# A change to a kernel

A Trainium2 kernel in Tile. Each change is traced through the code before it is run; then its result is given, and at the end why.

## The inputs

From the reference program:

~~~python
D_MODEL = 1024
BATCH = 1
SEQ = 256
DEPTH = 2
MLA_HEADS = 8
MLA_NOPE_DIM = 64
MLA_ROPE_DIM = 32
MLA_V_DIM = 64
MLA_Q_RANK = 384
MLA_KV_RANK = 256
MLA_QK_DIM = MLA_NOPE_DIM + MLA_ROPE_DIM
MOBA_HEADS = 8
MOBA_HEAD_DIM = 64
MOBA_WIDTH = MOBA_HEADS * MOBA_HEAD_DIM
MOBA_BLOCK = 256
MOBA_TOPK = 3
MOBA_Q_CHUNK = 16
CONV_CH = 512
CONV_WIDTH = 31
D_FF = 2816
FFN_CONV_WIDTH = 3
ATTN_Q_BLOCK = 128
ROPE_THETA = 10000.0
NORM_EPS = 1e-6
N_BRANCH = 3
D_IN = MLA_Q_RANK + MLA_KV_RANK + MLA_ROPE_DIM + 3 * MOBA_WIDTH + 2 * CONV_CH + N_BRANCH * D_MODEL
kernel_name = 'hybrid_mla_moba_conformer_convffn_adaln'
~~~

The reference program's inputs, by name, type and shape:

~~~text
x: float32 [1, 256, 1024]
c: float32 [1, 1024]
positions: int32 [1, 256]
w_mod: float32 [2, 1024, 6144]
b_mod: float32 [2, 6144]
mix_norm_g: float32 [2, 1024]
w_in: float32 [2, 1024, 6304]
mla_q_norm_g: float32 [2, 384]
w_uq: float32 [2, 384, 768]
mla_kv_norm_g: float32 [2, 256]
w_ukv: float32 [2, 256, 1024]
mla_qn_nope_g: float32 [2, 64]
mla_qn_rope_g: float32 [2, 32]
mla_kn_nope_g: float32 [2, 64]
mla_kn_rope_g: float32 [2, 32]
w_mla_o: float32 [2, 512, 1024]
moba_qn_g: float32 [2, 64]
moba_kn_g: float32 [2, 64]
w_moba_o: float32 [2, 512, 1024]
conv_dw_w: float32 [2, 31, 512]
conv_dw_b: float32 [2, 512]
conv_ln_g: float32 [2, 512]
conv_ln_b: float32 [2, 512]
w_conv_pw2: float32 [2, 512, 1024]
b_conv_pw2: float32 [2, 1024]
w_out: float32 [2, 1024, 1024]
ffn_norm_g: float32 [2, 1024]
w_up: float32 [2, 1024, 5632]
ffn_dw_w: float32 [2, 3, 5632]
ffn_dw_b: float32 [2, 5632]
w_down: float32 [2, 2816, 1024]
~~~

## The kernel

This version passes the check below. Parts that the changes do not touch are left out, as marked.

~~~python
import math
from contextlib import ExitStack
import concourse.bass as bass
import concourse.tile as tile
from concourse import mybir
from concourse._compat import with_exitstack
from concourse.masks import make_causal_mask, make_identity
F32 = mybir.dt.float32
F32R = mybir.dt.float32r
BF16 = mybir.dt.bfloat16
I32 = mybir.dt.int32
AF = mybir.ActivationFunctionType
ALU = mybir.AluOpType
AX = mybir.AxisListType
P = 128
S = 256
NB = 2
D = 1024
KD = 8
L = 2
H = 8
NF = 22
EPS = 1e-6
MASKED = -1e30
MAGIC = 12582912.0
COLS = {}
# ... lines 27 to 34 left out
NCOL = _o
def _two_pi_parts():
    parts, rest = [], 2.0 * math.pi
    for _ in range(4):
        e = math.floor(math.log2(rest))
        q = 2.0 ** (e - 11)
        p = math.floor(rest / q) * q
        parts.append(p)
        rest -= p
    return parts
@with_exitstack
def trunk_kernel(ctx, tc, xT, crow, ccol, pos, invf, modb_d, cols_d, grow_d, wm0, wm, win1, wv,
                 wci, wgc, wgab, wuq, wukv, wo3, wout, wup, wdn, out):
    nc = tc.nc
    te, ac, ve, gp, sy = nc.tensor, nc.scalar, nc.vector, nc.gpsimd, nc.sync
    cst = ctx.enter_context(tc.tile_pool(name="cst", bufs=1))
    per = ctx.enter_context(tc.tile_pool(name="per", bufs=1))
    wk = ctx.enter_context(tc.tile_pool(name="wk", bufs=2))
    psp = ctx.enter_context(tc.tile_pool(name="psp", bufs=4, space=bass.MemoryType.PSUM))
    uid = [0]
    def nm(s):
        uid[0] += 1
        return f"{s}_{uid[0]}"
    def psa():
        return psp.tile([P, 512], F32, tag="psa", name=nm("psa"), bufs=5)
    def psb():
        return psp.tile([P, 512], F32, tag="psb", name=nm("psb"), bufs=3)
    def e1():
        return wk.tile([P, S], F32, tag="e1", name=nm("e1"), bufs=6)
    def mq(n=D):
        return wk.tile([P, n], F32, tag="mq", name=nm("mq"), bufs=4)
    def ma(n=768):
        return wk.tile([P, n], F32, tag="ma", name=nm("ma"), bufs=4)
    def b2():
        return wk.tile([P, 512], F32, tag="b2", name=nm("b2"), bufs=3)
    def small(n, tag="sm", bufs=12):
        return wk.tile([P, n], F32, tag=tag, name=nm(tag), bufs=bufs)
    def wload(src, n):
        t = wk.tile([P, 2048], F32, tag="raw", name=nm("raw"), bufs=3)
        sy.dma_start(t[:, :n], src)
        return t
    hi_tags = [("whi", 4)]
    lo_tags = [("wlo", 3)]
    turn = [0]
    def split(raw):
        n = raw.shape[1]
        turn[0] += 1
        th, nh = hi_tags[turn[0] % len(hi_tags)]
        tl, nl = lo_tags[turn[0] % len(lo_tags)]
        hi = wk.tile([P, 1024], F32R, tag=th, name=nm("whi"), bufs=nh)
        lo = wk.tile([P, 1024], F32R, tag=tl, name=nm("wlo"), bufs=nl)
        ac.activation(hi[:, :n], raw, AF.Copy)
        ve.tensor_tensor(lo[:, :n], raw, hi[:, :n].bitcast(F32), op=ALU.subtract)
        return hi, lo
    def split2(raw, n, c):
        per_piece = max(1, 1024 // c)
        res = []
        for k0 in range(0, n, per_piece):
            kn = min(per_piece, n - k0)
            hi, lo = split(raw[:, k0 * c:(k0 + kn) * c])
            for k in range(kn):
                res.append((hi[:, k * c:(k + 1) * c], lo[:, k * c:(k + 1) * c]))
        return res
    def mm3(o, a, b, start, stop):
        te.matmul(o, a[0], b[0], start=start, stop=False)
        te.matmul(o, a[0], b[1], start=False, stop=False)
        te.matmul(o, a[1], b[0], start=False, stop=stop)
    ident = cst.tile([P, P], F32, name="ident")
    make_identity(nc, ident)
    identb = cst.tile([P, P], BF16, name="identb")
    make_identity(nc, identb)
    maskb = cst.tile([P, P], BF16, name="maskb")
    make_causal_mask(nc, maskb, MASKED)
    ones = cst.tile([P, 1], F32, name="ones")
    ve.memset(ones, 1.0)
    mean_w = cst.tile([P, P], F32, name="mean_w")
    ve.memset(mean_w, 1.0 / 512.0)
    mhalf = cst.tile([P, 24], F32, name="mhalf")
    ve.memset(mhalf, -0.5)
    x = per.tile([P, KD, S], F32, name="x")
# ... lines 115 to 118 left out
    cc = per.tile([P, KD], F32, name="cc")
    sy.dma_start(cc, ccol)
    modb = per.tile([P, L, 48], F32, name="modb")
    sy.dma_start(modb, modb_d)
    col, grow = {}, {}
    def load_cols(l):
        t = wk.tile([P, NCOL], F32, tag="col", name=nm("col"), bufs=1)
        sy.dma_start(t, cols_d[l])
        col[l] = t
        t = wk.tile([P, 192], F32, tag="grow", name=nm("grow"), bufs=1)
        sy.dma_start(t, grow_d[l])
        grow[l] = t
    load_cols(0)
    posi = per.tile([P, NB], I32, name="posi")
    sy.dma_start(posi, pos)
    invt = per.tile([P, 48], F32, name="invt")
    sy.dma_start(invt, invf)
    def cv(l, name):
        a, b = COLS[name]
        return col[l][:, a:b]
    def silu_inplace(dst, src, n, th):
        ac.activation(th, src, AF.Tanh, scale=0.5)
        ve.scalar_tensor_tensor(dst, th, 1.0, src, op0=ALU.add, op1=ALU.mult)
        ve.tensor_scalar(dst, dst, 0.5, None, op0=ALU.mult)
    cact = per.tile([P, KD], F32, name="cact")
# ... lines 144 to 147 left out
    mod = [per.tile([P, 48], F32, name=f"mod{l}") for l in range(L)]
    def mod_first(k):
        raw = wload(wm0[k], 2048)
        acc = small(2, "m0", 4)
        for i in range(2):
            junk = mq()
            ve.scalar_tensor_tensor(junk, raw[:, i * D:(i + 1) * D], 1.0, ca_row,
                                    op0=ALU.mult, op1=ALU.mult, accum_out=acc[:, i:i + 1])
            ve.tensor_tensor(mod[0][:, i * 8 + k:i * 8 + k + 1], acc[:, i:i + 1],
                             modb[:, 0, i * 8 + k:i * 8 + k + 1], op=ALU.add)
# ... lines 158 to 169 left out
        pt = psa()
# ... lines 171 to 177 left out
    def mod_rounds(*rounds):
        for l, r in rounds:
            yield from mod_round(l, r)
    def step(gen, n=1):
        for _ in range(n):
            next(gen, None)
    posf = per.tile([P, NB], F32, name="posf")
    ve.tensor_copy(posf, posi)
    trig = per.tile([P, 2, 96], F32, name="trig")
    def make_trig():
        ang = e1()[:, 0:192]
        for i in range(2):
            for b in range(NB):
                ve.tensor_scalar(ang[:, i * 96 + b * 48:i * 96 + b * 48 + 48], invt, posf[:, b:b + 1], None,
                                 op0=ALU.mult)
        kk = e1()[:, 0:192]
        kh = e1()[:, 0:192]
        for i in range(2):
            ve.tensor_scalar(kk[:, i * 96:i * 96 + 96], ang[:, i * 96:i * 96 + 96], 1.0 / (2.0 * math.pi),
                             0.25 * i, op0=ALU.mult, op1=ALU.add)
        ve.tensor_scalar(kk, kk, MAGIC, None, op0=ALU.add)
        ve.tensor_scalar(kk, kk, -MAGIC, None, op0=ALU.add)
        ve.tensor_scalar(kh, kk, 1.0 / 2048.0, None, op0=ALU.mult)
        ve.tensor_scalar(kh, kh, MAGIC, None, op0=ALU.add)
        ve.tensor_scalar(kh, kh, -MAGIC, None, op0=ALU.add)
        ve.tensor_scalar(kh, kh, 2048.0, None, op0=ALU.mult)
        ve.tensor_tensor(kk, kk, kh, op=ALU.subtract)
        c1, c2, c3, c4 = _two_pi_parts()
        for kt, c in ((kh, c1), (kk, c1), (kh, c2), (kk, c2), (kh, c3), (kk, c3), (kh, c4)):
            ve.scalar_tensor_tensor(ang, kt, -c, ang, op0=ALU.mult, op1=ALU.add)
        ve.tensor_scalar(ang[:, 96:192], ang[:, 96:192], math.pi / 2.0, None, op0=ALU.add)
        ve.tensor_scalar(ang, ang, 3.1415925, -3.1415925, op0=ALU.min, op1=ALU.max)
        ac.activation(trig.rearrange("p a b -> p (a b)"), ang, AF.Sin)
    cs2a = per.tile([P, 2, NB, 32], F32, name="cs2a")
    cs2b = per.tile([P, 2, NB, 64], F32, name="cs2b")
    def make_bases():
        tv = trig.rearrange("p i (b f) -> p i b f", b=NB)
        for dst, lo, w in ((cs2a, 0, 16), (cs2b, 16, 32)):
            sn = tv[:, 0, :, lo:lo + w]
            cs = tv[:, 1, :, lo:lo + w]
            ve.tensor_copy(dst[:, 0, :, 0:w], cs)
            ve.tensor_copy(dst[:, 0, :, w:2 * w], cs)
            ve.tensor_copy(dst[:, 1, :, 0:w], sn)
            ve.tensor_scalar(dst[:, 1, :, w:2 * w], sn, -1.0, None, op0=ALU.mult)
    def make_tables(l):
        ta = wk.tile([P, 2, NB, 2, 32], F32, tag="ta", name=nm("ta"), bufs=1)
        tb = wk.tile([P, 2, NB, 2, 64], F32, tag="tb", name=nm("tb"), bufs=1)
        for t, base, g, w in ((ta, cs2a, grow[l][:, 0:64], 32), (tb, cs2b, grow[l][:, 64:192], 64)):
            for i in range(2):
                for qk in range(2):
                    ve.tensor_tensor(t[:, i, :, qk, :], base[:, i, :, :],
                                     g[:, qk * w:(qk + 1) * w].unsqueeze(1).to_broadcast([P, NB, w]),
                                     op=ALU.mult)
        return ta, tb
    def rstd_of(ssum, n, scale):
        r = small(n, "rs", 8)
        ve.tensor_scalar(r, ssum, scale, EPS, op0=ALU.mult, op1=ALU.add)
        gp.tensor_tensor(r, r, mhalf[:, :n], op=ALU.pow)
        return r
    def sq_sums(srcs):
        st = psb()
        n = len(srcs)
        for k, src in enumerate(srcs):
            sq = e1()
            ac.activation(sq, src, AF.Square)
            for b in range(NB):
                te.matmul(st[:, b:b + 1], sq[:, b * P:(b + 1) * P], ones,
                          start=(k == 0 and b == 0), stop=(k == n - 1 and b == 1))
        return st[:, 0:NB]
    def bcast_rows(r):
        bc = psb()
        for b in range(NB):
            te.matmul(bc[:, b * P:(b + 1) * P], r[:, b:b + 1].to_broadcast([P, P]), ident,
                      start=True, stop=True)
        return bc[:, 0:S]
    def norm_stats():
        return bcast_rows(rstd_of(sq_sums([x[:, k, :] for k in range(KD)]), NB, 1.0 / D))
    def norm_tile(k, bc, gs, sh, hh, hl):
        t = e1()
        ve.scalar_tensor_tensor(t, x[:, k, :], gs, bc, op0=ALU.mult, op1=ALU.mult)
        ac.activation(hh[:, k, :], t, AF.Identity, bias=sh)
        ve.scalar_tensor_tensor(hl[:, k, :], t, sh, hh[:, k, :].bitcast(F32), op0=ALU.add, op1=ALU.subtract)
    def mod_gain(l, part, gname, lo=0, hi=8):
        t = small(hi - lo, "gs", 12)
        ve.scalar_tensor_tensor(t, mod[l][:, part * 8 + lo:part * 8 + hi], 1.0, cv(l, gname)[:, lo:hi],
                                op0=ALU.add, op1=ALU.mult)
        return t
    def new_h():
        hh = wk.tile([P, KD, S], F32R, tag="hh", name=nm("hh"), bufs=1)
        hl = wk.tile([P, KD, S], F32R, tag="hl", name=nm("hl"), bufs=1)
        return hh, hl
    def rope(dst1, dst2, a, b, w):
        ve.tensor_tensor(dst1, a[..., 0:w], b[..., w:2 * w], op=ALU.add)
        ve.tensor_tensor(dst2, a[..., w:2 * w], b[..., 0:w], op=ALU.add)
    def attn4(qT, kT, kdim, v, vd, scale, scq, oth, otl, oslot):
# ... lines 273 to 297 left out
        slots = []
        for h in range(4):
            pr = wk.tile([P, 384], F32, tag="p", name=nm("p"), bufs=3)
# ... lines 301 to 306 left out
            while len(slots) >= 4:
# ... lines 308 to 311 left out
                pt = wk.tile([P, 512], F32, tag="pT", name=nm("pT"), bufs=3)
# ... lines 313 to 334 left out
    def layer(l):
# ... lines 336 to 339 left out
        if l == 0:
            bcs = e1()
            ve.tensor_copy(bcs, bc)
            bc = bcs
        hh, hl = new_h()
        if l == 1:
            gs1 = mod_gain(l, 1, "mix_g")
        pq = [psb() for _ in range(2)]
        pkv = psb()
        pqk = [[psa() for _ in range(2)] for _ in range(2)]
        for k in range(KD):
# ... lines 351 to 357 left out
            w1 = split(raw[:, 0:672])
            w2 = split(raw[:, 672:1696])
            st, sp = (k == 0), (k == KD - 1)
            for b in range(NB):
                a = (hh[:, k, b * P:(b + 1) * P], hl[:, k, b * P:(b + 1) * P])
                mm3(pq[b][:, 0:416], a, [w[:, 0:416] for w in w1], st, sp)
                mm3(pkv[:, b * S:(b + 1) * S], a, [w[:, 416:672] for w in w1], st and b == 0, sp and b == 1)
                for i in range(2):
                    mm3(pqk[b][i], a, [w[:, i * 512:(i + 1) * 512] for w in w2], st, sp)
# ... lines 367 to 370 left out
        mods = mod_rounds((0, 1), (0, 2)) if l == 0 else mod_rounds((1, 2))
        qlh = wk.tile([P, 4, S], F32R, tag="lh0", name=nm("qlh"), bufs=1)
        qll = wk.tile([P, 4, S], F32R, tag="lh1", name=nm("qll"), bufs=1)
        klt = wk.tile([P, 4, S], F32R, tag="lh2", name=nm("klt"), bufs=1)
        klh, kll = klt[:, 0:2, :], klt[:, 2:4, :]
        lats = []
        lrs = []
        krs = []
        for b in range(NB):
            lat = ma(640)
            ac.activation(lat[:, 0:384], pq[b][:, 0:384], AF.Copy)
            ac.activation(lat[:, 384:640], pkv[:, b * S:(b + 1) * S], AF.Copy)
            kr = small(128, "kr", 2)
            ac.activation(kr[:, 96:128], pq[b][:, 384:416], AF.Copy)
            krs.append(kr)
            lss = small(3, "lss", 2)
            jk = b2()
            for i, (src, n) in enumerate(((lat[:, 0:384], 384), (lat[:, 384:640], 256), (kr[:, 96:128], 32))):
                ac.activation(jk[:, 0:n], src, AF.Square, scale=n ** -0.5, accum_out=lss[:, i:i + 1])
            lrs.append(rstd_of(lss, 3, 1.0))
            lats.append(lat)
        for g0, n, gname, dh, dl, off in ((0, 3, "q_g", qlh, qll, 0), (0, 2, "kv_g", klh, kll, 384)):
            for c in range(n):
                pt = psb()
                for b in range(NB):
                    te.transpose(pt[:, b * P:(b + 1) * P], lats[b][:, off + c * P:off + (c + 1) * P], ident)
                gcol = cv(l, gname)[:, c:c + 1]
                ac.activation(dh[:, c, :], pt[:, 0:S], AF.Identity, scale=gcol)
                ve.scalar_tensor_tensor(dl[:, c, :], pt[:, 0:S], gcol, dh[:, c, :].bitcast(F32),
                                        op0=ALU.mult, op1=ALU.subtract)
        qks = []
        for b in range(NB):
            t = mq()
            for i in range(2):
                ac.activation(t[:, i * 512:(i + 1) * 512], pqk[b][i], AF.Copy)
            qks.append(t)
        pv = [psb() for _ in range(2)]
        for u in range(2):
            raw = wload(wv[l, u], 2048)
            for kk, w in enumerate(split2(raw, 4, 512)):
                k = 4 * u + kk
                for b in range(NB):
                    mm3(pv[b], (hh[:, k, b * P:(b + 1) * P], hl[:, k, b * P:(b + 1) * P]), w, k == 0, k == KD - 1)
        vb = wk.tile([P, NB, 512], F32, tag="vb", name=nm("vb"), bufs=1)
        for b in range(NB):
            ac.activation(vb[:, b, :], pv[b], AF.Copy)
        qa = []
        kvs = []
        wq = split2(wload(wuq[l, :, 0:1536], 1536), 2, 768) + split2(wload(wuq[l, :, 1536:2304], 768), 1, 768)
        for b in range(NB):
            t = ma()
            for i in range(2):
                pp = psb()
                for k in range(3):
                    mm3(pp[:, 0:384], (qlh[:, k, b * P:(b + 1) * P], qll[:, k, b * P:(b + 1) * P]),
                        [w[:, i * 384:(i + 1) * 384] for w in wq[k]], k == 0, k == 2)
                ac.activation(t[:, i * 384:(i + 1) * 384], pp[:, 0:384], AF.Copy, scale=lrs[b][:, 0:1])
            qa.append(t)
        wkv = split2(wload(wukv[l], 2048), 2, 1024)
        for b in range(NB):
            t = wk.tile([P, H, P], F32, tag="kv", name=nm("kv"), bufs=2)
            tf = t.rearrange("p h c -> p (h c)")
            for i in range(2):
                pp = psb()
                for k in range(2):
                    mm3(pp, (klh[:, k, b * P:(b + 1) * P], kll[:, k, b * P:(b + 1) * P]),
                        [w[:, i * 512:(i + 1) * 512] for w in wkv[k]], k == 0, k == 1)
                ac.activation(tf[:, i * 512:(i + 1) * 512], pp, AF.Copy, scale=lrs[b][:, 1:2])
            kvs.append(t)
        qTb = wk.tile([P, 4, S], F32, tag="qkT", name=nm("qTb"), bufs=3)
        kTb = wk.tile([P, 4, S], F32, tag="qkT", name=nm("kTb"), bufs=3)
        scb = []
        for b in range(NB):
            sq = mq()
            ac.activation(sq, qks[b], AF.Square)
            ss = small(16, "ss", 2)
            ve.tensor_reduce(ss, sq.rearrange("p (g d) -> p g d", d=64), axis=AX.X, op=ALU.add)
            rr = rstd_of(ss, 16, 1.0 / 64.0)
            sc = small(8, "scb", 4)
            ve.tensor_scalar(sc, rr[:, 0:8], 64 ** -0.5, None, op0=ALU.mult)
            scb.append(sc)
            ra = qks[b]
            rb = mq()
            for t, i in ((rb, 1), (ra, 0)):
                for qk in range(2):
                    ve.tensor_tensor(t[:, qk * 512:(qk + 1) * 512].rearrange("p (h d) -> p h d", h=H),
# ... lines 457 to 463 left out
            for i, dst in ((0, qTb), (1, kTb)):
                pt = psa()
                for c in range(4):
                    te.transpose(pt[:, c * P:(c + 1) * P], ra[:, i * 512 + c * P:i * 512 + (c + 1) * P], ident)
                ac.activation(dst[:, :, b * P:(b + 1) * P], pt.rearrange("p (c t) -> p c t", c=4), AF.Copy)
        oah = wk.tile([P, 4, S], F32R, tag="oah", name=nm("oah"), bufs=1)
        oal = wk.tile([P, 4, S], F32R, tag="oal", name=nm("oal"), bufs=1)
        obh = wk.tile([P, 4, S], F32R, tag="obh", name=nm("obh"), bufs=1)
        obl = wk.tile([P, 4, S], F32R, tag="obl", name=nm("obl"), bufs=1)
        for g in range(2):
            attn4(lambda h: qTb[64 * g:64 * g + 64, h, :], lambda h: kTb[64 * g:64 * g + 64, h, :], 64,
                  lambda h, kb: vb[:, kb, (2 * h + g) * 64:(2 * h + g + 1) * 64], 64, None,
                  [scb[b][:, g::2] for b in range(NB)], obh, obl, 2 * g)
        gk = small(1, "gk", 2)
        ve.memset(gk, 1.0)
        ve.tensor_tensor(gk[0:64, :], cv(l, "nq_g")[0:64, :], cv(l, "nk_g")[0:64, :], op=ALU.mult)
        kfs = []
        for b in range(NB):
            q3 = qa[b].rearrange("p (h c) -> p h c", h=H)
            sq = ma()
            ac.activation(sq, qa[b], AF.Square)
            s3 = sq.rearrange("p (h c) -> p h c", h=H)
# ... lines 486 to 512 left out
            rope(kr[:, 0:16], kr[:, 16:32], kr[:, 32:64], kr[:, 64:96], 16)
            ve.tensor_copy(kf[:, :, 64:96], kr[:, 0:32].unsqueeze(1).to_broadcast([P, H, 32]))
            kfs.append(kf)
        for g in range(2):
            qT = wk.tile([P, 4, S], F32, tag="qkT", name=nm("qT"), bufs=3)
            kT = wk.tile([P, 4, S], F32, tag="qkT", name=nm("kT"), bufs=3)
            for b in range(NB):
                q3 = qa[b].rearrange("p (h c) -> p h c", h=H)
                for src, dst, sc in ((q3, qT, 1.0), (kfs[b], kT, gk[0:96, :])):
                    pt = psa()
                    for h in range(4):
                        te.transpose(pt[0:96, h * P:(h + 1) * P], src[:, 4 * g + h, :], ident)
                    ac.activation(dst[0:96, :, b * P:(b + 1) * P], pt[0:96, :].rearrange("p (h t) -> p h t", h=4),
                                  AF.Copy, scale=sc)
            attn4(lambda h: qT[0:96, h, :], lambda h: kT[0:96, h, :], 96,
                  lambda h, kb, g=g: kvs[kb][:, 4 * g + h, 64:128], 64, 96 ** -0.5, None, oah, oal, 2 * g)
        upad = wk.tile([P, 4, S + 30], F32, tag="lh0", name=nm("upad"), bufs=1)
        ve.memset(upad[:, :, 0:30], 0.0)
        cacc = wk.tile([P, 4, S], F32, tag="lh2", name=nm("cacc"), bufs=1)
        cw = wk.tile([P, 124], F32, tag="cw", name=nm("cw"), bufs=1)
        ve.tensor_scalar(cw, cv(l, "cdw_w"), 0.5, None, op0=ALU.mult)
        for j in range(4):
            pp = psb()
            for k, w in enumerate(split2(wload(wci[l, j], 2048), 8, 256)):
                for i in range(2):
                    mm3(pp[:, i * S:(i + 1) * S], [t[:, i * P:(i + 1) * P] for t in w],
                        (hh[:, k, :], hl[:, k, :]), k == 0 and i == 0, k == KD - 1 and i == 1)
            step(mods)
            th = e1()
            ac.activation(th, pp[:, S:2 * S], AF.Tanh, scale=0.5)
            ve.scalar_tensor_tensor(upad[:, j, 30:30 + S], th, 1.0, pp[:, 0:S], op0=ALU.add, op1=ALU.mult)
        thc = wk.tile([P, KD, S], F32, tag="thc", name=nm("thc"), bufs=1)
        for u in range(4):
            pp = psb()
            for k, w in enumerate(split2(wload(wgc[l, u], 2048), 8, 256)):
                for i in range(2):
                    mm3(pp[:, i * S:(i + 1) * S], [t[:, i * P:(i + 1) * P] for t in w],
                        (hh[:, k, :], hl[:, k, :]), k == 0 and i == 0, k == KD - 1 and i == 1)
            ac.activation(thc[:, 2 * u:2 * u + 2, :].rearrange("p c t -> p (c t)"), pp, AF.Tanh, scale=0.5)
            step(mods)
        for j in range(4):
            aj = cacc[:, j, :]
            ve.tensor_scalar(aj, upad[:, j, 0:S], cw[:, j * 31:j * 31 + 1], cv(l, "cdw_b")[:, j:j + 1],
                             op0=ALU.mult, op1=ALU.add)
            for t in range(1, 31):
                ve.scalar_tensor_tensor(aj, upad[:, j, t:t + S], cw[:, j * 31 + t:j * 31 + t + 1], aj,
                                        op0=ALU.mult, op1=ALU.add)
        mean = psb()
        for j in range(4):
            te.matmul(mean[:, 0:S], mean_w, cacc[:, j, :], start=(j == 0), stop=(j == 3))
        for j in range(4):
            ve.tensor_tensor(cacc[:, j, :], cacc[:, j, :], mean[:, 0:S], op=ALU.subtract)
        cbc = bcast_rows(rstd_of(sq_sums([cacc[:, j, :] for j in range(4)]), NB, 1.0 / 512.0))
        hg = small(8, "hg", 2)
        ve.tensor_scalar(hg[:, 0:4], cv(l, "ln_g"), 0.5, None, op0=ALU.mult)
        ve.tensor_scalar(hg[:, 4:8], cv(l, "ln_b"), 0.5, None, op0=ALU.mult)
        uh = wk.tile([P, 4, S], F32R, tag="lh0", name=nm("uh"), bufs=1)
        ul = wk.tile([P, 4, S], F32R, tag="lh1", name=nm("ul"), bufs=1)
        for j in range(4):
            y = e1()
            ve.tensor_tensor(y, cacc[:, j, :], cbc, op=ALU.mult)
            th = e1()
            ac.activation(th, y, AF.Tanh, scale=hg[:, j:j + 1], bias=hg[:, 4 + j:5 + j])
            z = e1()
            ac.activation(z, y, AF.Identity, scale=cv(l, "ln_g")[:, j:j + 1], bias=cv(l, "ln_b")[:, j:j + 1])
            ve.scalar_tensor_tensor(z, th, 1.0, z, op0=ALU.add, op1=ALU.mult)
            ac.activation(uh[:, j, :], z, AF.Copy)
            ve.tensor_tensor(ul[:, j, :], z, uh[:, j, :].bitcast(F32), op=ALU.subtract)
        g1h = small(8, "g1h", 2)
        ve.tensor_scalar(g1h, mod[l][:, 16:24], 0.5, None, op0=ALU.mult)
# ... lines 583 to 585 left out
        def project(j):
            if not acc:
                acc.extend(psa() for _ in range(4))
            if j % 2 == 0:
                wor[:] = split2(wload(wout[l, j // 2], 2048), 2, 1024)
            for n in range(KD):
                mm3(acc[n // 2][:, (n % 2) * S:(n % 2 + 1) * S], [t[:, n * P:(n + 1) * P] for t in wor[j % 2]],
                    merged[j], j == 0 and n % 2 == 0, j == KD - 1 and n % 2 == 1)
        brs = ((oah, oal), (obh, obl), (uh, ul))
        for j in range(KD):
            pg = psb()
            for k, w in enumerate(split2(wload(wgab[l, j], 2048), 8, 256)):
                for i in range(2):
                    mm3(pg[:, i * S:(i + 1) * S], [t[:, i * P:(i + 1) * P] for t in w],
                        (hh[:, k, :], hl[:, k, :]), k == 0 and i == 0, k == KD - 1 and i == 1)
            thg = b2()
            ac.activation(thg, pg, AF.Tanh, scale=0.5)
            wo = split2(wload(wo3[l, j], 1536), 3, 512)
            pab = psb()
# ... lines 605 to 616 left out
            mh = wk.tile([P, S], F32R, tag="mh", name=nm("mh"), bufs=3)
            ml = wk.tile([P, S], F32R, tag="ml", name=nm("ml"), bufs=3)
# ... lines 619 to 624 left out
        project(KD - 1)
        step(mods, 16)
        for n in range(KD):
            ve.scalar_tensor_tensor(x[:, n, :], acc[n // 2][:, (n % 2) * S:(n % 2 + 1) * S], g1h[:, n:n + 1],
                                    x[:, n, :], op0=ALU.mult, op1=ALU.add)
        gs2 = mod_gain(l, 4, "ffn_g")
        bc = norm_stats()
        hh, hl = new_h()
        for k in range(KD):
            norm_tile(k, bc, gs2[:, k:k + 1], mod[l][:, 24 + k:25 + k], hh, hl)
        fw = wk.tile([P, 3, 44], F32, tag="fw", name=nm("fw"), bufs=1)
        fb = wk.tile([P, 44], F32, tag="fb", name=nm("fb"), bufs=1)
# ... lines 637 to 643 left out
        mods = mod_rounds((1, 0), (1, 1)) if l == 0 else iter(())
        def down(j):
            if not acc2:
                acc2.extend(psa() for _ in range(4))
            w = split2(wload(wdn[l, j], 1024), 1, 1024)[0]
            for n in range(KD):
                mm3(acc2[n // 2][:, (n % 2) * S:(n % 2 + 1) * S], [t[:, n * P:(n + 1) * P] for t in w],
                    acts[j], j == 0 and n % 2 == 0, j == NF - 1 and n % 2 == 1)
        hi_tags[:] = [("whi", 4), ("mq", 4)]
        lo_tags[:] = [("wlo", 3), ("qkT", 3)]
        for j in range(NF):
            pp = psb()
            for k, w in enumerate(split2(wload(wup[l, j], 2048), 8, 256)):
                for i in range(2):
# ... lines 658 to 673 left out
            mh = wk.tile([P, S], F32R, tag="mh", name=nm("mh"), bufs=3)
            ml = wk.tile([P, S], F32R, tag="ml", name=nm("ml"), bufs=3)
# ... lines 676 to 682 left out
        hi_tags[:] = [("whi", 4)]
        lo_tags[:] = [("wlo", 3)]
        for n in range(KD):
            ve.scalar_tensor_tensor(x[:, n, :], acc2[n // 2][:, (n % 2) * S:(n % 2 + 1) * S],
# ... lines 687 to 691 left out
def _layouts(x, c, positions, w_mod, b_mod, mix_norm_g, w_in, mla_q_norm_g, w_uq, mla_kv_norm_g, w_ukv,
# ... lines 693 to 696 left out
    def colz(v):
        return v.reshape(L, -1, P).transpose(0, 2, 1)
    def kp(w):
        return w.reshape(L, -1, P, w.shape[-1])
    def units(w, n):
        k = w.shape[1] // P
        return w.reshape(L, k, P, -1, n).transpose(0, 3, 2, 1, 4).reshape(L, -1, P, k * n)
# ... lines 704 to 713 left out
    cols = np.concatenate([parts[n] for n in COLS], axis=2)
    grow = np.concatenate([mla_qn_rope_g, mla_kn_rope_g, moba_qn_g, moba_kn_g], axis=1)
    inv = [1.0 / (np.float32(10000.0) ** (np.arange(0, d, 2, dtype=np.float32) / np.float32(d))) for d in (32, 64)]
    gates = w_in[:, :, 3232:].reshape(L, D, 3, KD, P)
    ci = w_in[:, :, 2208:3232].reshape(L, D, 2, 4, P)
    moba_o = w_moba_o.reshape(L, 4, 2, 64, D).transpose(0, 2, 1, 3, 4).reshape(L, 512, D)
    o3 = np.stack([w_mla_o, moba_o, w_conv_pw2], axis=1).reshape(L, 3, 4, P, KD, P)
    ab = w_up.reshape(L, D, 2, NF, P)
    a = {
# ... lines 723 to 729 left out
        "grow": np.broadcast_to(grow[:, None, :], (L, P, 192)),
        "wm0": w_mod[0, :, 0:2048].reshape(D, 2, KD, P).transpose(2, 3, 1, 0).reshape(KD, P, 2048),
        "wm": w_mod.reshape(L, KD, P, 3, 2048).transpose(0, 3, 1, 2, 4),
        "win1": kp(np.concatenate([w_in[:, :, 0:384], w_in[:, :, 640:672], w_in[:, :, 384:640], w_in[:, :, 672:1696]], axis=2)),
        "wv": w_in[:, :, 1696:2208].reshape(L, 2, 4, P, 512).transpose(0, 1, 3, 2, 4).reshape(L, 2, P, 2048),
        "wci": units(ci.transpose(0, 1, 3, 2, 4).reshape(L, D, D), 256),
        "wgc": units(gates[:, :, 2].reshape(L, D, D), 256),
        "wgab": units(gates[:, :, 0:2].transpose(0, 1, 3, 2, 4).reshape(L, D, 2 * D), 256),
        "wuq": w_uq.reshape(L, 3, P, 768).transpose(0, 2, 1, 3).reshape(L, P, 2304),
        "wukv": w_ukv.reshape(L, 2, P, D).transpose(0, 2, 1, 3).reshape(L, P, 2 * D),
# ... lines 740 to 743 left out
    }
    return {k: np.ascontiguousarray(v) for k, v in a.items()}
_ORDER = ["xT", "crow", "ccol", "pos", "invf", "modb", "cols", "grow", "wm0", "wm", "win1", "wv", "wci", "wgc", "wgab",
          "wuq", "wukv", "wo3", "wout", "wup", "wdn"]
def kernel(**inputs):
    import numpy as _np
    import concourse.bacc as _bacc
    from concourse.bass_utils import run_bass_kernel_spmd as _run
    laid = _layouts(**{k: _np.asarray(v) for k, v in inputs.items()})
    nc = _bacc.Bacc("TRN2", target_bir_lowering=False, num_devices=1)
    arrays, args = {}, []
    for n in _ORDER:
        arrays[f"in_{n}"] = laid[n]
        args.append(nc.dram_tensor(f"in_{n}", laid[n].shape, mybir.dt.from_np(laid[n].dtype),
                                   kind="ExternalInput").ap())
    o = nc.dram_tensor("out_0_dram", (P, KD, S), F32, kind="ExternalOutput").ap()
    with tile.TileContext(nc) as tc:
        trunk_kernel(tc, *args, o)
    r = _run(nc, [arrays], core_ids=[0])
    got = r.results[0]["out_0_dram"]
    return _np.ascontiguousarray(got.transpose(2, 1, 0)).reshape(1, S, D)
~~~

## The check

Each version is built for the chip and then run in the instruction-level simulator with its race detector on. The run must end, and the outputs must be finite and agree with the reference within bounds. A version can fail by a data race, a semaphore race, a deadlock, NaN or inf, wrong values, a read of memory that it has not written, or a refusal by the build. The simulator fills memory that was never written with NaN and refuses most reads of bytes that still belong to an earlier tile. Tile gives a tile its slot at its first write; tiles of one tag take their slots in the order in which the code first writes them, while other ready work may be reordered; a deadlock over slots is found when the kernel is built.

## Change 1, to the kernel above

~~~diff
--- before.py
+++ after.py
@@ -43,8 +43,8 @@
         rest -= p
     return parts
 @with_exitstack
-def trunk_kernel(ctx, tc, xT, crow, ccol, pos, invf, modb_d, cols_d, grow_d, wm0, wm, win1, wv,
-                 wci, wgc, wgab, wuq, wukv, wo3, wout, wup, wdn, out):
+def trunk_kernel(ctx, tc, xT, crow, ccol, pos, invf, modb_d, cols_d, grow_d, wm0, wm, win1, wqkv,
+                  wgc, wgab, wuq, wukv, wo3, wout, wup, wdn, out):
     nc = tc.nc
     te, ac, ve, gp, sy = nc.tensor, nc.scalar, nc.vector, nc.gpsimd, nc.sync
     cst = ctx.enter_context(tc.tile_pool(name="cst", bufs=1))
@@ -62,7 +62,7 @@
     def e1():
         return wk.tile([P, S], F32, tag="e1", name=nm("e1"), bufs=6)
     def mq(n=D):
-        return wk.tile([P, n], F32, tag="mq", name=nm("mq"), bufs=4)
+        return wk.tile([P, n], F32, tag="mq", name=nm("mq"), bufs=3)
     def ma(n=768):
         return wk.tile([P, n], F32, tag="ma", name=nm("ma"), bufs=4)
     def b2():
@@ -344,9 +344,15 @@
         hh, hl = new_h()
         if l == 1:
             gs1 = mod_gain(l, 1, "mix_g")
+        def rows(pp, w, k, b, start, stop):
+            mm3(pp, (hh[:, k, b * P:(b + 1) * P], hl[:, k, b * P:(b + 1) * P]), w, start, stop)
+        def cols2(pp, w, k, first, last):
+            for i in range(2):
+                mm3(pp[:, i * S:(i + 1) * S], [t[:, i * P:(i + 1) * P] for t in w],
+                    (hh[:, k, :], hl[:, k, :]), first and i == 0, last and i == 1)
         pq = [psb() for _ in range(2)]
         pkv = psb()
-        pqk = [[psa() for _ in range(2)] for _ in range(2)]
+        pci = [psa() for _ in range(4)]
         for k in range(KD):
             if l == 0:
                 mod_first(k)
@@ -359,11 +365,10 @@
             w2 = split(raw[:, 672:1696])
             st, sp = (k == 0), (k == KD - 1)
             for b in range(NB):
-                a = (hh[:, k, b * P:(b + 1) * P], hl[:, k, b * P:(b + 1) * P])
-                mm3(pq[b][:, 0:416], a, [w[:, 0:416] for w in w1], st, sp)
-                mm3(pkv[:, b * S:(b + 1) * S], a, [w[:, 416:672] for w in w1], st and b == 0, sp and b == 1)
-                for i in range(2):
-                    mm3(pqk[b][i], a, [w[:, i * 512:(i + 1) * 512] for w in w2], st, sp)
+                rows(pq[b][:, 0:416], [w[:, 0:416] for w in w1], k, b, st, sp)
+                rows(pkv[:, b * S:(b + 1) * S], [w[:, 416:672] for w in w1], k, b, st and b == 0, sp and b == 1)
+            for j in range(4):
+                cols2(pci[j], [w[:, j * S:(j + 1) * S] for w in w2], k, st, sp)
         if l == 0:
             make_trig()
             make_bases()
@@ -373,74 +378,85 @@
         qll = wk.tile([P, 4, S], F32R, tag="lh1", name=nm("qll"), bufs=1)
         klt = wk.tile([P, 4, S], F32R, tag="lh2", name=nm("klt"), bufs=1)
         klh, kll = klt[:, 0:2, :], klt[:, 2:4, :]
-        lats = []
-        lrs = []
-        krs = []
-        for b in range(NB):
+        lats, lrs, krs = [], [], []
+        def lat_evac(b):
             lat = ma(640)
             ac.activation(lat[:, 0:384], pq[b][:, 0:384], AF.Copy)
             ac.activation(lat[:, 384:640], pkv[:, b * S:(b + 1) * S], AF.Copy)
             kr = small(128, "kr", 2)
             ac.activation(kr[:, 96:128], pq[b][:, 384:416], AF.Copy)
+            lats.append(lat)
             krs.append(kr)
+        def lat_rstd(b):
             lss = small(3, "lss", 2)
             jk = b2()
-            for i, (src, n) in enumerate(((lat[:, 0:384], 384), (lat[:, 384:640], 256), (kr[:, 96:128], 32))):
+            for i, (src, n) in enumerate(((lats[b][:, 0:384], 384), (lats[b][:, 384:640], 256),
+                                          (krs[b][:, 96:128], 32))):
                 ac.activation(jk[:, 0:n], src, AF.Square, scale=n ** -0.5, accum_out=lss[:, i:i + 1])
             lrs.append(rstd_of(lss, 3, 1.0))
-            lats.append(lat)
-        for g0, n, gname, dh, dl, off in ((0, 3, "q_g", qlh, qll, 0), (0, 2, "kv_g", klh, kll, 384)):
-            for c in range(n):
-                pt = psb()
-                for b in range(NB):
-                    te.transpose(pt[:, b * P:(b + 1) * P], lats[b][:, off + c * P:off + (c + 1) * P], ident)
-                gcol = cv(l, gname)[:, c:c + 1]
-                ac.activation(dh[:, c, :], pt[:, 0:S], AF.Identity, scale=gcol)
-                ve.scalar_tensor_tensor(dl[:, c, :], pt[:, 0:S], gcol, dh[:, c, :].bitcast(F32),
-                                        op0=ALU.mult, op1=ALU.subtract)
-        qks = []
-        for b in range(NB):
-            t = mq()
-            for i in range(2):
-                ac.activation(t[:, i * 512:(i + 1) * 512], pqk[b][i], AF.Copy)
-            qks.append(t)
-        pv = [psb() for _ in range(2)]
-        for u in range(2):
-            raw = wload(wv[l, u], 2048)
-            for kk, w in enumerate(split2(raw, 4, 512)):
-                k = 4 * u + kk
-                for b in range(NB):
-                    mm3(pv[b], (hh[:, k, b * P:(b + 1) * P], hl[:, k, b * P:(b + 1) * P]), w, k == 0, k == KD - 1)
+        def lat_T():
+            for n, gname, dh, dl, off in ((3, "q_g", qlh, qll, 0), (2, "kv_g", klh, kll, 384)):
+                for c in range(n):
+                    pt = psb()
+                    for b in range(NB):
+                        te.transpose(pt[:, b * P:(b + 1) * P], lats[b][:, off + c * P:off + (c + 1) * P], ident)
+                    gcol = cv(l, gname)[:, c:c + 1]
+                    ac.activation(dh[:, c, :], pt[:, 0:S], AF.Identity, scale=gcol)
+                    ve.scalar_tensor_tensor(dl[:, c, :], pt[:, 0:S], gcol, dh[:, c, :].bitcast(F32),
+                                            op0=ALU.mult, op1=ALU.subtract)
+        upad = wk.tile([P, 4, S + 30], F32, tag="upad", name=nm("upad"), bufs=1)
+        ve.memset(upad[:, :, 0:30], 0.0)
+        cw = wk.tile([P, 124], F32, tag="cw", name=nm("cw"), bufs=1)
+        ve.tensor_scalar(cw, cv(l, "cdw_w"), 0.5, None, op0=ALU.mult)
+        def glu(j):
+            th = e1()
+            ac.activation(th, pci[j][:, S:2 * S], AF.Tanh, scale=0.5)
+            ve.scalar_tensor_tensor(upad[:, j, 30:30 + S], th, 1.0, pci[j][:, 0:S], op0=ALU.add, op1=ALU.mult)
+        qks = [None, None]
         vb = wk.tile([P, NB, 512], F32, tag="vb", name=nm("vb"), bufs=1)
-        for b in range(NB):
-            ac.activation(vb[:, b, :], pv[b], AF.Copy)
-        qa = []
-        kvs = []
-        wq = split2(wload(wuq[l, :, 0:1536], 1536), 2, 768) + split2(wload(wuq[l, :, 1536:2304], 768), 1, 768)
-        for b in range(NB):
-            t = ma()
-            for i in range(2):
-                pp = psb()
-                for k in range(3):
-                    mm3(pp[:, 0:384], (qlh[:, k, b * P:(b + 1) * P], qll[:, k, b * P:(b + 1) * P]),
-                        [w[:, i * 384:(i + 1) * 384] for w in wq[k]], k == 0, k == 2)
-                ac.activation(t[:, i * 384:(i + 1) * 384], pp[:, 0:384], AF.Copy, scale=lrs[b][:, 0:1])
-            qa.append(t)
-        wkv = split2(wload(wukv[l], 2048), 2, 1024)
-        for b in range(NB):
-            t = wk.tile([P, H, P], F32, tag="kv", name=nm("kv"), bufs=2)
-            tf = t.rearrange("p h c -> p (h c)")
-            for i in range(2):
-                pp = psb()
-                for k in range(2):
-                    mm3(pp, (klh[:, k, b * P:(b + 1) * P], kll[:, k, b * P:(b + 1) * P]),
-                        [w[:, i * 512:(i + 1) * 512] for w in wkv[k]], k == 0, k == 1)
-                ac.activation(tf[:, i * 512:(i + 1) * 512], pp, AF.Copy, scale=lrs[b][:, 1:2])
-            kvs.append(t)
-        qTb = wk.tile([P, 4, S], F32, tag="qkT", name=nm("qTb"), bufs=3)
-        kTb = wk.tile([P, 4, S], F32, tag="qkT", name=nm("kTb"), bufs=3)
-        scb = []
-        for b in range(NB):
+        def proj_qkv(i):
+            pp = [psa() for _ in range(2)]
+            for u in range(2):
+                for kk, w in enumerate(split2(wload(wqkv[l, i, u], 2048), 4, 512)):
+                    k = 4 * u + kk
+                    for b in range(NB):
+                        rows(pp[b], w, k, b, k == 0, k == KD - 1)
+            for b in range(NB):
+                if i < 2:
+                    if qks[b] is None:
+                        qks[b] = mq()
+                    ac.activation(qks[b][:, i * 512:(i + 1) * 512], pp[b], AF.Copy)
+                else:
+                    ac.activation(vb[:, b, :], pp[b], AF.Copy)
+        qa, kvs = [], []
+        def up_q():
+            wq = split2(wload(wuq[l, :, 0:1536], 1536), 2, 768) + split2(wload(wuq[l, :, 1536:2304], 768), 1, 768)
+            for b in range(NB):
+                t = ma()
+                for i in range(2):
+                    pp = psb()
+                    for k in range(3):
+                        mm3(pp[:, 0:384], (qlh[:, k, b * P:(b + 1) * P], qll[:, k, b * P:(b + 1) * P]),
+                            [w[:, i * 384:(i + 1) * 384] for w in wq[k]], k == 0, k == 2)
+                    ac.activation(t[:, i * 384:(i + 1) * 384], pp[:, 0:384], AF.Copy, scale=lrs[b][:, 0:1])
+                qa.append(t)
+        def up_kv():
+            wkv = split2(wload(wukv[l], 2048), 2, 1024)
+            for b in range(NB):
+                t = wk.tile([P, H, P], F32, tag="kv", name=nm("kv"), bufs=2)
+                tf = t.rearrange("p h c -> p (h c)")
+                for i in range(2):
+                    pp = psb()
+                    for k in range(2):
+                        mm3(pp, (klh[:, k, b * P:(b + 1) * P], kll[:, k, b * P:(b + 1) * P]),
+                            [w[:, i * 512:(i + 1) * 512] for w in wkv[k]], k == 0, k == 1)
+                    ac.activation(tf[:, i * 512:(i + 1) * 512], pp, AF.Copy, scale=lrs[b][:, 1:2])
+                kvs.append(t)
+        qTb, kTb, scb = [], [], []
+        def moba_prep(b):
+            if b == 0:
+                qTb.append(wk.tile([P, 4, S], F32, tag="qkT", name=nm("qTb"), bufs=3))
+                kTb.append(wk.tile([P, 4, S], F32, tag="qkT", name=nm("kTb"), bufs=3))
             sq = mq()
             ac.activation(sq, qks[b], AF.Square)
             ss = small(16, "ss", 2)
@@ -450,7 +466,7 @@
             ve.tensor_scalar(sc, rr[:, 0:8], 64 ** -0.5, None, op0=ALU.mult)
             scb.append(sc)
             ra = qks[b]
-            rb = mq()
+            rb = sq
             for t, i in ((rb, 1), (ra, 0)):
                 for qk in range(2):
                     ve.tensor_tensor(t[:, qk * 512:(qk + 1) * 512].rearrange("p (h d) -> p h d", h=H),
@@ -461,7 +477,7 @@
             rope(av[..., 0:32], av[..., 32:64], av, bv, 32)
             kview = ra[:, 512:1024].rearrange("p (h d) -> p h d", h=H)
             ve.tensor_tensor(kview, kview, rr[:, 8:16].unsqueeze(2).to_broadcast([P, H, 64]), op=ALU.mult)
-            for i, dst in ((0, qTb), (1, kTb)):
+            for i, dst in ((0, qTb[0]), (1, kTb[0])):
                 pt = psa()
                 for c in range(4):
                     te.transpose(pt[:, c * P:(c + 1) * P], ra[:, i * 512 + c * P:i * 512 + (c + 1) * P], ident)
@@ -470,15 +486,15 @@
         oal = wk.tile([P, 4, S], F32R, tag="oal", name=nm("oal"), bufs=1)
         obh = wk.tile([P, 4, S], F32R, tag="obh", name=nm("obh"), bufs=1)
         obl = wk.tile([P, 4, S], F32R, tag="obl", name=nm("obl"), bufs=1)
-        for g in range(2):
-            attn4(lambda h: qTb[64 * g:64 * g + 64, h, :], lambda h: kTb[64 * g:64 * g + 64, h, :], 64,
+        def moba_attn(g):
+            attn4(lambda h: qTb[0][64 * g:64 * g + 64, h, :], lambda h: kTb[0][64 * g:64 * g + 64, h, :], 64,
                   lambda h, kb: vb[:, kb, (2 * h + g) * 64:(2 * h + g + 1) * 64], 64, None,
                   [scb[b][:, g::2] for b in range(NB)], obh, obl, 2 * g)
         gk = small(1, "gk", 2)
         ve.memset(gk, 1.0)
         ve.tensor_tensor(gk[0:64, :], cv(l, "nq_g")[0:64, :], cv(l, "nk_g")[0:64, :], op=ALU.mult)
         kfs = []
-        for b in range(NB):
+        def mla_prep(b):
             q3 = qa[b].rearrange("p (h c) -> p h c", h=H)
             sq = ma()
             ac.activation(sq, qa[b], AF.Square)
@@ -513,7 +529,7 @@
             rope(kr[:, 0:16], kr[:, 16:32], kr[:, 32:64], kr[:, 64:96], 16)
             ve.tensor_copy(kf[:, :, 64:96], kr[:, 0:32].unsqueeze(1).to_broadcast([P, H, 32]))
             kfs.append(kf)
-        for g in range(2):
+        def mla_attn(g):
             qT = wk.tile([P, 4, S], F32, tag="qkT", name=nm("qT"), bufs=3)
             kT = wk.tile([P, 4, S], F32, tag="qkT", name=nm("kT"), bufs=3)
             for b in range(NB):
@@ -526,58 +542,83 @@
                                   AF.Copy, scale=sc)
             attn4(lambda h: qT[0:96, h, :], lambda h: kT[0:96, h, :], 96,
                   lambda h, kb, g=g: kvs[kb][:, 4 * g + h, 64:128], 64, 96 ** -0.5, None, oah, oal, 2 * g)
-        upad = wk.tile([P, 4, S + 30], F32, tag="lh0", name=nm("upad"), bufs=1)
-        ve.memset(upad[:, :, 0:30], 0.0)
-        cacc = wk.tile([P, 4, S], F32, tag="lh2", name=nm("cacc"), bufs=1)
-        cw = wk.tile([P, 124], F32, tag="cw", name=nm("cw"), bufs=1)
-        ve.tensor_scalar(cw, cv(l, "cdw_w"), 0.5, None, op0=ALU.mult)
-        for j in range(4):
-            pp = psb()
-            for k, w in enumerate(split2(wload(wci[l, j], 2048), 8, 256)):
-                for i in range(2):
-                    mm3(pp[:, i * S:(i + 1) * S], [t[:, i * P:(i + 1) * P] for t in w],
-                        (hh[:, k, :], hl[:, k, :]), k == 0 and i == 0, k == KD - 1 and i == 1)
-            step(mods)
-            th = e1()
-            ac.activation(th, pp[:, S:2 * S], AF.Tanh, scale=0.5)
-            ve.scalar_tensor_tensor(upad[:, j, 30:30 + S], th, 1.0, pp[:, 0:S], op0=ALU.add, op1=ALU.mult)
         thc = wk.tile([P, KD, S], F32, tag="thc", name=nm("thc"), bufs=1)
-        for u in range(4):
+        def gate_c(u):
             pp = psb()
             for k, w in enumerate(split2(wload(wgc[l, u], 2048), 8, 256)):
-                for i in range(2):
-                    mm3(pp[:, i * S:(i + 1) * S], [t[:, i * P:(i + 1) * P] for t in w],
-                        (hh[:, k, :], hl[:, k, :]), k == 0 and i == 0, k == KD - 1 and i == 1)
+                cols2(pp, w, k, k == 0, k == KD - 1)
             ac.activation(thc[:, 2 * u:2 * u + 2, :].rearrange("p c t -> p (c t)"), pp, AF.Tanh, scale=0.5)
-            step(mods)
-        for j in range(4):
-            aj = cacc[:, j, :]
+        cacc = []
+        def conv(j):
+            if j == 0:
+                cacc.append(wk.tile([P, 4, S], F32, tag="lh2", name=nm("cacc"), bufs=1))
+            aj = cacc[0][:, j, :]
             ve.tensor_scalar(aj, upad[:, j, 0:S], cw[:, j * 31:j * 31 + 1], cv(l, "cdw_b")[:, j:j + 1],
                              op0=ALU.mult, op1=ALU.add)
             for t in range(1, 31):
                 ve.scalar_tensor_tensor(aj, upad[:, j, t:t + S], cw[:, j * 31 + t:j * 31 + t + 1], aj,
                                         op0=ALU.mult, op1=ALU.add)
-        mean = psb()
+        uhl = []
+        def conv_norm():
+            ca = cacc[0]
+            mean = psb()
+            for j in range(4):
+                te.matmul(mean[:, 0:S], mean_w, ca[:, j, :], start=(j == 0), stop=(j == 3))
+            for j in range(4):
+                ve.tensor_tensor(ca[:, j, :], ca[:, j, :], mean[:, 0:S], op=ALU.subtract)
+            cbc = bcast_rows(rstd_of(sq_sums([ca[:, j, :] for j in range(4)]), NB, 1.0 / 512.0))
+            hg = small(8, "hg", 2)
+            ve.tensor_scalar(hg[:, 0:4], cv(l, "ln_g"), 0.5, None, op0=ALU.mult)
+            ve.tensor_scalar(hg[:, 4:8], cv(l, "ln_b"), 0.5, None, op0=ALU.mult)
+            uh = wk.tile([P, 4, S], F32R, tag="lh0", name=nm("uh"), bufs=1)
+            ul = wk.tile([P, 4, S], F32R, tag="lh1", name=nm("ul"), bufs=1)
+            for j in range(4):
+                y = e1()
+                ve.tensor_tensor(y, ca[:, j, :], cbc, op=ALU.mult)
+                th = e1()
+                ac.activation(th, y, AF.Tanh, scale=hg[:, j:j + 1], bias=hg[:, 4 + j:5 + j])
+                z = e1()
+                ac.activation(z, y, AF.Identity, scale=cv(l, "ln_g")[:, j:j + 1], bias=cv(l, "ln_b")[:, j:j + 1])
+                ve.scalar_tensor_tensor(z, th, 1.0, z, op0=ALU.add, op1=ALU.mult)
+                ac.activation(uh[:, j, :], z, AF.Copy)
+                ve.tensor_tensor(ul[:, j, :], z, uh[:, j, :].bitcast(F32), op=ALU.subtract)
+            uhl.extend((uh, ul))
+        for b in range(NB):
+            lat_evac(b)
         for j in range(4):
-            te.matmul(mean[:, 0:S], mean_w, cacc[:, j, :], start=(j == 0), stop=(j == 3))
-        for j in range(4):
-            ve.tensor_tensor(cacc[:, j, :], cacc[:, j, :], mean[:, 0:S], op=ALU.subtract)
-        cbc = bcast_rows(rstd_of(sq_sums([cacc[:, j, :] for j in range(4)]), NB, 1.0 / 512.0))
-        hg = small(8, "hg", 2)
-        ve.tensor_scalar(hg[:, 0:4], cv(l, "ln_g"), 0.5, None, op0=ALU.mult)
-        ve.tensor_scalar(hg[:, 4:8], cv(l, "ln_b"), 0.5, None, op0=ALU.mult)
-        uh = wk.tile([P, 4, S], F32R, tag="lh0", name=nm("uh"), bufs=1)
-        ul = wk.tile([P, 4, S], F32R, tag="lh1", name=nm("ul"), bufs=1)
-        for j in range(4):
-            y = e1()
-            ve.tensor_tensor(y, cacc[:, j, :], cbc, op=ALU.mult)
-            th = e1()
-            ac.activation(th, y, AF.Tanh, scale=hg[:, j:j + 1], bias=hg[:, 4 + j:5 + j])
-            z = e1()
-            ac.activation(z, y, AF.Identity, scale=cv(l, "ln_g")[:, j:j + 1], bias=cv(l, "ln_b")[:, j:j + 1])
-            ve.scalar_tensor_tensor(z, th, 1.0, z, op0=ALU.add, op1=ALU.mult)
-            ac.activation(uh[:, j, :], z, AF.Copy)
-            ve.tensor_tensor(ul[:, j, :], z, uh[:, j, :].bitcast(F32), op=ALU.subtract)
+            glu(j)
+        for b in range(NB):
+            lat_rstd(b)
+        lat_T()
+        proj_qkv(0)
+        up_q()
+        up_kv()
+        proj_qkv(1)
+        mla_prep(0)
+        step(mods)
+        mla_prep(1)
+        proj_qkv(2)
+        step(mods)
+        mla_attn(0)
+        moba_prep(0)
+        moba_prep(1)
+        gate_c(0)
+        step(mods)
+        mla_attn(1)
+        gate_c(1)
+        step(mods)
+        conv(0)
+        moba_attn(0)
+        gate_c(2)
+        step(mods)
+        conv(1)
+        moba_attn(1)
+        gate_c(3)
+        step(mods)
+        conv(2)
+        conv(3)
+        conv_norm()
+        uh, ul = uhl
         g1h = small(8, "g1h", 2)
         ve.tensor_scalar(g1h, mod[l][:, 16:24], 0.5, None, op0=ALU.mult)
         wor = []
@@ -595,9 +636,7 @@
         for j in range(KD):
             pg = psb()
             for k, w in enumerate(split2(wload(wgab[l, j], 2048), 8, 256)):
-                for i in range(2):
-                    mm3(pg[:, i * S:(i + 1) * S], [t[:, i * P:(i + 1) * P] for t in w],
-                        (hh[:, k, :], hl[:, k, :]), k == 0 and i == 0, k == KD - 1 and i == 1)
+                cols2(pg, w, k, k == 0, k == KD - 1)
             thg = b2()
             ac.activation(thg, pg, AF.Tanh, scale=0.5)
             wo = split2(wload(wo3[l, j], 1536), 3, 512)
@@ -649,7 +688,7 @@
             for n in range(KD):
                 mm3(acc2[n // 2][:, (n % 2) * S:(n % 2 + 1) * S], [t[:, n * P:(n + 1) * P] for t in w],
                     acts[j], j == 0 and n % 2 == 0, j == NF - 1 and n % 2 == 1)
-        hi_tags[:] = [("whi", 4), ("mq", 4)]
+        hi_tags[:] = [("whi", 4), ("mq", 3)]
         lo_tags[:] = [("wlo", 3), ("qkT", 3)]
         for j in range(NF):
             pp = psb()
@@ -715,7 +754,7 @@
     grow = np.concatenate([mla_qn_rope_g, mla_kn_rope_g, moba_qn_g, moba_kn_g], axis=1)
     inv = [1.0 / (np.float32(10000.0) ** (np.arange(0, d, 2, dtype=np.float32) / np.float32(d))) for d in (32, 64)]
     gates = w_in[:, :, 3232:].reshape(L, D, 3, KD, P)
-    ci = w_in[:, :, 2208:3232].reshape(L, D, 2, 4, P)
+    ci = w_in[:, :, 2208:3232].reshape(L, D, 2, 4, P).transpose(0, 1, 3, 2, 4).reshape(L, D, D)
     moba_o = w_moba_o.reshape(L, 4, 2, 64, D).transpose(0, 2, 1, 3, 4).reshape(L, 512, D)
     o3 = np.stack([w_mla_o, moba_o, w_conv_pw2], axis=1).reshape(L, 3, 4, P, KD, P)
     ab = w_up.reshape(L, D, 2, NF, P)
@@ -730,9 +769,8 @@
         "grow": np.broadcast_to(grow[:, None, :], (L, P, 192)),
         "wm0": w_mod[0, :, 0:2048].reshape(D, 2, KD, P).transpose(2, 3, 1, 0).reshape(KD, P, 2048),
         "wm": w_mod.reshape(L, KD, P, 3, 2048).transpose(0, 3, 1, 2, 4),
-        "win1": kp(np.concatenate([w_in[:, :, 0:384], w_in[:, :, 640:672], w_in[:, :, 384:640], w_in[:, :, 672:1696]], axis=2)),
-        "wv": w_in[:, :, 1696:2208].reshape(L, 2, 4, P, 512).transpose(0, 1, 3, 2, 4).reshape(L, 2, P, 2048),
-        "wci": units(ci.transpose(0, 1, 3, 2, 4).reshape(L, D, D), 256),
+        "win1": kp(np.concatenate([w_in[:, :, 0:384], w_in[:, :, 640:672], w_in[:, :, 384:640], ci], axis=2)),
+        "wqkv": w_in[:, :, 672:2208].reshape(L, 2, 4, P, 3, 512).transpose(0, 4, 1, 3, 2, 5).reshape(L, 3, 2, P, 2048),
         "wgc": units(gates[:, :, 2].reshape(L, D, D), 256),
         "wgab": units(gates[:, :, 0:2].transpose(0, 1, 3, 2, 4).reshape(L, D, 2 * D), 256),
         "wuq": w_uq.reshape(L, 3, P, 768).transpose(0, 2, 1, 3).reshape(L, P, 2304),
@@ -743,7 +781,7 @@
         "wdn": kp(w_down),
     }
     return {k: np.ascontiguousarray(v) for k, v in a.items()}
-_ORDER = ["xT", "crow", "ccol", "pos", "invf", "modb", "cols", "grow", "wm0", "wm", "win1", "wv", "wci", "wgc", "wgab",
+_ORDER = ["xT", "crow", "ccol", "pos", "invf", "modb", "cols", "grow", "wm0", "wm", "win1", "wqkv", "wgc", "wgab",
           "wuq", "wukv", "wo3", "wout", "wup", "wdn"]
 def kernel(**inputs):
     import numpy as _np
~~~

### Trace

1. The hunks in the diff's order.
 - The signature takes `wqkv` in place of `wv` and `wci`.
 - Tag `mq` goes from 4 to 3 slots.
 - New helpers `rows` and `cols2`. Four `pci` tiles (`psa`) replace the four `pqk` tiles.
 - The first k loop now makes the conv input rather than MoBA q/k.
 - The latent, q/k/v, up-projection and preparation blocks become functions. `upad` gets a tag of its own, `rb = sq`, and `qTb`/`kTb` are created in `moba_prep(0)`.
 - `moba_attn`, `mla_prep`, `mla_attn`, `gate_c`, `conv` and `conv_norm` become functions, and a new call order follows. `cacc` stays in `lh2`, `uh`/`ul` in `lh0`/`lh1`.
 - `cols2` serves the `wgab` loop; `hi_tags` names ("mq", 3).
 - The host side alters `ci`, `win1`, `wqkv` and `_ORDER`.

2. Space. `mq` loses one slot of 1024·4 = 4096 bytes. `upad` adds 4·286·4 = 4576 bytes. `lh0` was sized by its largest tile, the old `upad` (4576), and now by `qlh` (4·256·4 = 4096), which frees 480. The sum is +4576 − 480 − 4096 = 0 bytes. No growth.

3. Host layout. Does `win1` still have 1696 columns? 384+32+256+1024 = 1696, and `split(raw[:, 672:1696])` takes the last 1024. `ci` becomes (L, D, 4, 2, P) flattened, so columns j·256..j·256+127 are the value half and the next 128 the gate half. `cols2(pci[j], [w[:, j * S:(j + 1) * S] ...])` puts value channels in `pci[j][:, 0:S]` and gate channels in `[:, S:2*S]`, which is what `glu` reads. `wqkv` slices columns 672..2207, 1536 = 3·512; `reshape(L, 2, 4, P, 3, 512).transpose(0, 4, 1, 3, 2, 5)` gives [l, i, u] a [P, 4·512] block, piece kk being row block 4u+kk. That agrees with `k = 4 * u + kk`. `_ORDER` and the signature list the same names in the same order. Values agree.

4. PSUM flags in `cols2`. For k=0, i=0 the first product has start=True and clears the bits of the whole 2 KiB bank, as the Trainium skill's PSUM page states. For i=1 start is False, the bits of columns 256..511 are clear, so it overwrites. For k=1..7 both halves add. At k=7, i=1 stop is set. No second start falls in that bank. In `proj_qkv`, `pp[0]` and `pp[1]` are two banks, each started once at k=0. Sound.

5. PSUM slots early in the layer. `pq` and `pkv` use 3 of 3 `psb`, first written in the order pq[0], pkv, pq[1], as before. `pci` uses 4 of 5 `psa`. `lat_evac` reads all `psb` tiles out before `lat_T` asks for one. `proj_qkv(0)` needs two `psa`: the fifth slot, and one freed by `glu(0)`, which needs only `e1` and `upad`. Progress is possible.

6. Tag `mq` with 3 slots. `proj_qkv(0)` writes qks[0] and qks[1]; `proj_qkv(1)` reuses them through `if qks[b] is None`. `moba_prep(0)` takes the third for `sq`; `rb = sq` overwrites it only after `ve.tensor_reduce(ss, ...)` reads it, a dependence Tile tracks on the tile. `moba_prep(1)` takes a slot after `sq` or qks[0] is released. Three suffice here. Whether `mod_round` uses `mq` is left out.

7. Tags `lh0`, `lh1`, `lh2`. `qlh`/`qll`/`klt` are last read in `up_q` and `up_kv`; `cacc` is first written in `conv(0)`, `uh`/`ul` in `conv_norm`, all later in code. `upad[:, :, 0:30]` is written by the memset and columns 30..285 by `glu`, while `conv` reads at most t+S = 30+256 = 286 columns. Covered. `gk` is written before the first `mla_attn` call, and `vb` by `proj_qkv(2)` before `moba_attn(0)`.

8. Tag `ma`: lats take two slots, last read in `lat_T`; `qa` takes two; `mla_prep(0)` and `(1)` follow in the earlier order. Part of `mla_prep` is left out, so nothing more can be said of it from the print.

9. Tag `qkT`, `bufs=3`. Do the new calls keep at most three tiles live? First writes in code order:
 - `mla_attn(0)`: `qT` and `kT`, call them Q0 and K0; slots 1 and 2.
 - `moba_prep(0)`: the loop `for i, dst in ((0, qTb[0]), (1, kTb[0]))` writes qTb (slot 3), then kTb. kTb waits until Q0 or K0 is released, after the attention in `mla_attn(0)`. That work is earlier, so kTb gets, say, slot 1.
 - `mla_attn(1)`: Q1 is written first (slot 2), then K1.

 At K1 the slots hold kTb, Q1 and qTb.

10. What could free a slot for K1? Q1 is read by the score products of `attn4(lambda h: qT[0:96, h, :], lambda h: kT[0:96, h, :], ...)` in the same call, which also need K1, so Q1 is not released first. qTb and kTb are read by `moba_attn(0)` and, through `qTb[0][64 * g:64 * g + 64, h, :]` with g=1, by `moba_attn(1)`. Both stand after `mla_attn(1)` in the call list.

11. Could the scheduler run both `moba_attn` calls ahead of K1, since other ready work may be reordered? They share no data with `mla_attn(1)`, but they share tags. `attn4` makes `pr = wk.tile([P, 384], F32, tag="p", ..., bufs=3)` for each of its four heads, and `pt` under `pT`. Tiles of one tag are first written in code order, so the first `p` tile of `moba_attn(0)` comes after the four `p` tiles of `mla_attn(1)`. Those are the per-head attention tiles of the call whose keys are K1. The lines filling `pr` are partly left out, but the call passes its keys only as `kT`, and all four heads need it.

12. The cycle is then K1 → release of qTb or kTb → `moba_attn(0)` and `(1)` → their `p` tiles → `p` tiles of `mla_attn(1)` → K1. A check against the earlier order: qTb, kTb, Q0 filled three slots and K0 waited on MoBA attention that stood before it, so there the wait was on earlier work. Now it is on later work. The case is met in layer 0 already and depends on no timing.

13. Remaining places. `lo_tags` with ("qkT", 3) comes only in the feed-forward part, after all these tiles. ("mq", 3) agrees with `mq()`; two splits of one `split2` alternate tags, so three slots serve. `cw` and `upad` with one slot wait in layer 1 for layer 0's `conv`, which is earlier. Nothing further.

14. Weighing. Layouts, flags, space and the other tags close. The one fault is four live `qkT` tiles (qTb, kTb, Q1, K1) in three slots, with release only in later code. It holds on every schedule that keeps tag order and would be found as a slot deadlock when the kernel is built, before any run. The forecast is a deadlock.

Verdict before the run: it deadlocks (chance of passing: 4 in 100).

### Result

The version deadlocked.

~~~text
DeadlockException: Deadlock detected!
Tile col_928_5862 (needed by I-5863, InstDMACopy from kernel.py::126) is waiting for a slot of tag 'col' of pool 'wk' (bufs=1); all of that tag's slots are held by col_2_97.
Tile kT_284_1413 (needed by I-1425, InstActivation from kernel.py::541) is waiting for a slot of tag 'qkT' of pool 'wk' (bufs=3); all of that tag's slots are held by kTb_263_1289, qT_283_1412, qTb_262_1288.
Tile psb_428_2282 (needed by I-2284, InstMatmult from kernel.py::99) is waiting for a slot of tag 'psb' of pool 'psp' (bufs=3); all of that tag's slots are held by psb_395_2072, psb_407_2143, psb_416_2211.
Tile whi_442_2347 (needed by I-2349, InstActivation from kernel.py::86) is waiting for a slot of tag 'whi' of pool 'wk' (bufs=4); all of that tag's slots are held by whi_403_2135, whi_424_2274, whi_426_2278, whi_440_2343.
Tile wlo_441_2344 (needed by I-2346, InstTensorTensor from kernel.py::87) is waiting for a slot of tag 'wlo' of pool 'wk' (bufs=3); all of that tag's slots are held by wlo_404_2136, wlo_425_2275, wlo_427_2279.
Tile raw_451_2436 (needed by I-2437, InstDMACopy from kernel.py::74) is waiting for a slot of tag 'raw' of pool 'wk' (bufs=3); all of that tag's slots are held by raw_434_2331, raw_439_2341, raw_445_2376.
If the tiles on a line above must be live at the same time, raise bufs= for their tag or give some of them another tag.
  line 798, in kernel: with tile.TileContext(nc) as tc:
~~~

## Trying a fix

Steps 9 to 12 found this fault: kT_284 is K1, and the holders kTb_263, qT_283 and qTb_262 are kTb, Q1 and qTb. Calling `mla_attn(1)` before `moba_prep(0)` makes every wait point to earlier code; a fourth `qkT` slot would cost 4096 bytes more.

~~~diff
--- before.py
+++ after.py
@@ -601,9 +601,9 @@
         step(mods)
         mla_attn(0)
+        mla_attn(1)
         moba_prep(0)
         moba_prep(1)
         gate_c(0)
         step(mods)
-        mla_attn(1)
         gate_c(1)
         step(mods)
~~~

Q0, K0 and Q1 fill the three slots. K1 waits for Q0 or K0, and qTb and kTb wait for MLA tiles whose readers now stand earlier. No bytes or tiles are added, and the mods steps keep their places. The two `qks` tiles stay in `mq` during `mla_attn(1)`, leaving one slot. A second deadlock or an error behind the build fault, likely in the left-out lines of `mod_round` or `mla_prep`, is the remaining risk; it looks small. Chance of passing: 83 in 100.

The patched version read memory that it had not written, or went out of bounds.

~~~text
RuntimeError: Attempt to read data for sbuf tensor mod0_115 (id: 24) accessed memory that's uninitialized
~~~

### A second try, on top of the first

The first fault is gone: the version now builds and runs, and another fault that the deadlock hid shows. The message names mod0_115, the tile `mod0` of layer 0. For l == 0, `mods` is `mod_rounds((0, 1), (0, 2))`, and 2048 columns a round make 16 of the 48, so round 1 is columns 16 to 31. `g1h` reads 16:24. Before `g1h` the first kernel took 4 steps in its `wci` loop and 4 in its `wgc` loop, 8 in all. The new call order has six. `wm` holds KD = 8 pieces a round, so round 1 likely writes its columns only at step eight. The steps after `g1h` come too late for it in code order. The repair can supply two steps; after `conv(3)` no `mq` or attention tile is still needed.

~~~diff
--- before.py
+++ after.py
@@ -618,4 +618,5 @@
         conv(2)
         conv(3)
+        step(mods, 2)
         conv_norm()
         uh, ul = uhl
~~~

Eight steps again stand before `g1h`, the count with which the first kernel passed, so columns 16 to 23 are written before they are read. Later steps lead on to round 2 as before. The two added steps bring no new tag, and by then `qks` and the `qkT` tiles have had their last reads in code. What remains is a third fault behind this one, since the left-out lines of `mod_round` rest on inference. Chance of passing: 90 in 100.

The patched version passed the check.

The run confirms that both moves together pass the check; the patched version was not run on a chip. The patch cures both faults. It gives up the MoBA preparation and `gate_c(0)` between the two MLA calls. That two steps are the least that serves was not tested, and the eighth step rests on the left-out `mod_round`. "no `mq` or attention tile is still needed" is too wide: `oah`, `oal`, `obh` and `obl` are read later through `brs`.

## Why change 1 failed

The slot rule is the check's own: tiles of one tag are first written in code order, so a tile beyond `bufs` needs a holder whose readers can all run without waiting for that tile. Readers that stand earlier in the code can, as long as all that they wait for stands earlier too; readers that stand later can only if nothing ties them to that tile. In the passing kernel both MoBA `attn4` calls stood before the MLA `qT` and `kT`, so `kT` waited on earlier work. That the MoBA attention cannot overtake likely rests on the `p` tiles of `attn4`; the message does not print this link. The waits on other tags likely follow from the same stall.

The second fault has another rule: a read takes what earlier code has written, and a write that the code places later neither supplies it nor is waited for. A generator's work stands where `step` is called, so dropping calls moves writes of `mod[0]` behind `g1h`. Before the change the conv and gate loops stepped often enough. Layer 1 was protected otherwise: its round 1 is in the generator made for layer 0's feed-forward part, whose `step` calls are likely in the left-out lines.

On a chip. The build stops while the instructions are being ordered, so no program exists and nothing reaches a chip.

The trace in hindsight. The forecast was right, and steps 9 to 12 decided it. Step 11 rests partly on left-out lines of `attn4`; the message shows no wait on `p`, which fits, since those tiles would lack keys rather than slots.

Step 13 closed with "Nothing further" without counting `step(mods)`. Step 14 then called the slot cycle "The one fault", which is false. The trace so missed a second fault, which showed once the build went through: six single steps stood before `g1h` where there had been eight. The first result settled the slot cycle alone. The pass of the patched version bears out the layouts of step 3 and the flags of step 4 within the check's bounds.

To carry over. When calls that share a tag are reordered, list that tag's first writes in the new order and, for each tile beyond `bufs`, check that some held tile has its last reader before that point in the code, or that its later readers can run without waiting for the new tile, through data or through the order of another tag. When calls that advance a generator are moved or dropped, count them again before each read of what it writes.
